# A change to a kernel

A Trainium2 kernel in Tile for eight cores. Each change is traced through the code before it is run; then its result is given, and at the end why.

## The inputs

From the reference program:

~~~python
D_MODEL = 1024
BATCH = 1
SEQ = 1024
DEPTH = 1
D_MIX = D_MODEL
EPS = 1e-6
NEG = -1e30
FORCE = 1e6
F_FLOOR = 1e-30
NSA_HEADS = 8
NSA_KV_GROUPS = 2
NSA_HD = 64
CMP_LEN = 32
CMP_STRIDE = 16
CMP_HID = 256
SEL_BLOCK = 64
SEL_TOPK = 16
SEL_QBLOCK = 32
WINDOW = 512
WIN_QBLOCK = 128
HG_HEADS = 4
HG_DK = 128
HG_DV = 128
HG_CHUNK = 64
D_FF = 2752
NSA_WIDTH = NSA_HEADS * NSA_HD
HG_WIDTH = HG_HEADS * HG_DV
KV_W = NSA_KV_GROUPS * NSA_HD
IN_SIZES = (NSA_WIDTH, KV_W, KV_W, KV_W, KV_W, KV_W, KV_W, NSA_HEADS * 3,
            HG_HEADS * HG_DK, HG_HEADS * HG_DK, HG_WIDTH, HG_WIDTH)
IN_COLS = sum(IN_SIZES)
IN_SPLITS = tuple(int(v) for v in np.cumsum(IN_SIZES)[:-1])
kernel_name = "hymba_nsa_hgrn2_macaron_alibi"
_drawn_inputs = setup_float32
def setup_float32(seed: int = 0) -> dict:
    key = jax.random.key(0)
    ks = jax.random.split(key, 20)
    nrm = lambda k, shape, s: jax.random.normal(k, shape, jnp.float32) * s
    gain = lambda k, shape: 1.0 + 0.02 * jax.random.normal(k, shape, jnp.float32)
    L = DEPTH
    return {
        "x": jax.random.normal(ks[0], (BATCH, SEQ, D_MODEL), jnp.float32),
        "ffn1_norm": gain(ks[1], (L, D_MODEL)),
        "ffn1_w_gu": nrm(ks[2], (L, D_MODEL, 2 * D_FF), D_MODEL ** -0.5),
        "ffn1_w_down": nrm(ks[3], (L, D_FF, D_MODEL), D_FF ** -0.5),
        "mix_norm": gain(ks[4], (L, D_MODEL)),
        "w_in": nrm(ks[5], (L, D_MODEL, IN_COLS), D_MODEL ** -0.5),
        "cmp_pos_k": nrm(ks[6], (L, CMP_LEN, NSA_HD), 0.02),
        "cmp_pos_v": nrm(ks[7], (L, CMP_LEN, NSA_HD), 0.02),
        "cmp_k_w1": nrm(ks[8], (L, CMP_LEN * NSA_HD, CMP_HID), (CMP_LEN * NSA_HD) ** -0.5),
        "cmp_k_w2": nrm(ks[9], (L, CMP_HID, NSA_HD), CMP_HID ** -0.5),
        "cmp_v_w1": nrm(ks[10], (L, CMP_LEN * NSA_HD, CMP_HID), (CMP_LEN * NSA_HD) ** -0.5),
        "cmp_v_w2": nrm(ks[11], (L, CMP_HID, NSA_HD), CMP_HID ** -0.5),
        "hgrn_lower_bound": nrm(ks[12], (L, HG_HEADS * HG_DK), 0.1),
        "hgrn_out_norm": gain(ks[13], (L, HG_DV)),
        "w_out": nrm(ks[14], (L, D_MIX, D_MODEL), D_MIX ** -0.5),
        "ffn2_norm": gain(ks[15], (L, D_MODEL)),
        "ffn2_w_gu": nrm(ks[16], (L, D_MODEL, 2 * D_FF), D_MODEL ** -0.5),
        "ffn2_w_down": nrm(ks[17], (L, D_FF, D_MODEL), D_FF ** -0.5),
        "final_norm": gain(ks[18], (D_MODEL,)),
    }
def setup_float32(seed=0):
    import zlib
    import numpy as np
    out = dict(_drawn_inputs(seed))
    spreads = {}
    factors = {'ffn1_norm': 5.719,
     'mix_norm': 4.62,
     'cmp_pos_k': 200.0,
     'cmp_pos_v': 200.0,
     'hgrn_out_norm': 19.886,
     'ffn2_norm': 21.707,
     'final_norm': 24.589}
    for name, (base, spread) in spreads.items():
        noise = np.random.default_rng([zlib.crc32(name.encode()), seed]).standard_normal(out[name].shape)
        drawn = base * np.exp(spread * noise) if base else spread * noise
        out[name] = __import__('jax').numpy.asarray(drawn.astype(out[name].dtype))
    for name, factor in factors.items():
        out[name] = (out[name] * factor).astype(out[name].dtype)
    return out
def setup_inputs():
    return {k: jnp.asarray(v).astype(jnp.bfloat16) for k, v in setup_float32(0).items()}
~~~

## The kernel

This version passes the check below. Parts that the changes do not touch are left out, as marked.

~~~python
import numpy as np
import ml_dtypes
import concourse.bass as bass
from concourse import mybir
from concourse.replica_groups import CoreAddress, get_cc_xor_peer_info, get_dma_mask_from_physical, logical_to_physical_core_id
F32 = mybir.dt.float32
BF = mybir.dt.bfloat16
U8 = mybir.dt.uint8
ACT = mybir.ActivationFunctionType
OP = mybir.AluOpType
AX = mybir.AxisListType
GROUPS = [list(range(8))]
D = 1024
FF = 2752
EPS = 1e-6
LOG_FLOOR = float(np.log(np.float32(1e-30)))
LEVELS = (64, 32, 16, 8, 4, 2, 1)
BIG = -1e30
AUG = 98
def input_shard_spec():
    return {"x": (None, ("core_a", "core_b"), None)}
def _bf(a):
    return np.ascontiguousarray(np.asarray(a, np.float32)).astype(ml_dtypes.bfloat16)
def _constants():
    i = np.arange(128)
    ident = np.eye(128)
# ... lines 27 to 51 left out
    for l, h in enumerate(LEVELS):
        lm[:, l] = (s // (2 * h) == t // (2 * h)) & (s % (2 * h) < h) & (t % (2 * h) >= h)
    lm[:, len(LEVELS)] = s == t
    return _bf(cb), _bf(aug), _bf(slope), flag, lm
def kernel(tc, ins, outs):
    nc = tc.nc
# ... lines 58 to 62 left out
    lm_d = nc.inline_tensor(lm_np, name="lmd")
    x, out = ins["x"], outs[0]
    w_in = ins["w_in"][0]
    with (
        tc.sbuf_pool(name="const", bufs=1) as cp,
        tc.sbuf_pool(name="w", bufs=8) as wp,
        tc.sbuf_pool(name="dn", bufs=3) as dp,
        tc.sbuf_pool(name="act", bufs=1) as ap,
        tc.sbuf_pool(name="tmp", bufs=2) as tp,
        tc.sbuf_pool(name="pt", bufs=6) as ptp,
        tc.psum_pool(name="mm", bufs=4) as pm,
        tc.psum_pool(name="big", bufs=2) as pb,
    ):
        pid = nc.sync.partition_id()
        half = pid % 2
        def after(inst, target, sync=True):
            cls = mybir.DependencyClass.Sync if sync else mybir.DependencyClass.NoSync
            tc.add_manual_dep(inst.ins, target.ins.name, mybir.DependencyInfo(cls, mybir.DependencyReason.DATA), reason="order")
            return inst
        def bank(name, dt=F32, cols=512, tag="mm"):
            return pm.tile([128, cols], dt, name=name, tag=tag, bufs=1 if tag == "hg" else 3)
        cb = cp.tile([128, 896], BF, name="cb")
        nc.sync.dma_start(out=cb[:, 0:128], in_=cb_d[:, 0:128])
        xr = [ap.tile([128, D], BF, name=f"xr{t}", tag=f"xr{t}") for t in range(2)]
        nc.sync.dma_start(out=xr[0][:], in_=x[0, bass.ds(half * 128, 128), :])
        nc.sync.dma_start(out=xr[1][:], in_=x[0, bass.ds(128 - half * 128, 128), :])
        ident2 = cp.tile([128, 128], BF, name="ident2")
        nc.vector.tensor_scalar(ident2[:], cb[:, 0:128], 2.0, None, OP.mult)
        identh = cp.tile([128, 128], BF, name="identh")
        nc.vector.tensor_scalar(identh[:], cb[:, 0:128], 0.5, None, OP.mult)
        ident, m_diag, m_win = cb[:, 0:128], cb[:, 128:256], cb[:, 256:384]
        m_cmp = cb[:, 384:896].rearrange("p (i c) -> p i c", c=64)
        gn = cp.tile([8, 128], BF, name="gn")
        nc.sync.dma_start(out=gn[:], in_=ins["ffn1_norm"][0].rearrange("(a b) -> a b", b=128))
        mhalf = cp.tile([128, 8], F32, name="mhalf")
        nc.gpsimd.memset(mhalf[:], -0.5)
        zeros = cp.tile([128, 128], F32, name="zeros")
        gps = bank("gps", BF, 1024)
        nc.tensor.transpose(gps[:, 0:8], gn[:], ident[0:8, 0:8])
        gT = cp.tile([128, 8], F32, name="gT")
        nc.vector.tensor_copy(gT[:], gps[:, 0:8])
        def rstd_of(ss, n, scale):
            v = tp.tile([128, 8], F32, name="rv", tag="rv")
            nc.vector.tensor_scalar(v[:, :n], ss, scale, EPS, OP.mult, OP.add)
            r = tp.tile([128, 8], F32, name="rr", tag="rr")
            nc.gpsimd.tensor_tensor(r[:, :n], v[:, :n], mhalf[:, :n], OP.pow)
            return r
        def norm_T(src, g_idx, dst, make_half=None, eps=EPS, gain=None):
            ss = tp.tile([128, 2], F32, name="ss", tag="ss")
            v = tp.tile([128, 2], F32, name="v", tag="v")
            for n in range(2):
                if make_half:
                    make_half(n)
                junk = tp.tile([128, 512], BF, name="junk", tag="junk")
                nc.scalar.activation(junk[:], src[:, n * 512:(n + 1) * 512], ACT.Square, accum_out=ss[:, n: n + 1])
                if n == 0:
                    nc.vector.tensor_scalar(v[:, 0:1], ss[:, 0:1], 1.0 / D, eps, OP.mult, OP.add)
                else:
                    nc.vector.scalar_tensor_tensor(v[:, 1:2], ss[:, 1:2], 1.0 / D, v[:, 0:1], OP.mult, OP.add)
            r = tp.tile([128, 1], F32, name="rn", tag="rn")
            nc.gpsimd.tensor_tensor(r[:], v[:, 1:2], mhalf[:, 0:1], OP.pow)
            if dst is None:
                return r
            xn = tp.tile([128, D], BF, name="xn", tag="xn")
            for j in range(2):
                sl = slice(j * 512, (j + 1) * 512)
                if gain is None:
                    last = nc.vector.tensor_scalar(xn[:, sl], src[:, sl], r[:, 0:1], None, OP.mult)
                else:
                    last = nc.vector.scalar_tensor_tensor(xn[:, sl], src[:, sl], r[:, 0:1], gain[:, sl], OP.mult, OP.mult)
            for j in range(2):
                ps = bank("trp", BF, 1024)
                for k in range(4):
                    nc.tensor.transpose(ps[:, k * 128:(k + 1) * 128], xn[:, (4 * j + k) * 128:(4 * j + k + 1) * 128], ident)
                if gain is not None:
                    (nc.vector.tensor_copy if j else nc.scalar.copy)(dst[:, 4 * j: 4 * j + 4, :], ps[:, 0:512].rearrange("p (k r) -> p k r", r=128))
                    continue
                nc.vector.tensor_tensor(
                    dst[:, 4 * j: 4 * j + 4, :],
                    ps[:, 0:512].rearrange("p (k r) -> p k r", r=128),
                    gT[:, g_idx * 8 + 4 * j: g_idx * 8 + 4 * j + 4].unsqueeze(2).broadcast_to([128, 4, 128]),
                    OP.mult,
                )
            return last
        FH = FF // 2
        CH = [256, 256, 512, 352]
        w_gu, w_down = ins["ffn1_w_gu"][0], ins["ffn1_w_down"][0]
        gu1, dn1 = [], []
        def load_gu1(c):
            pair = []
            for s in range(2):
                t = wp.tile([128, 8, 512], BF, name="wgu", tag="w")
                nc.sync.dma_start(out=t[:, :, : CH[c]], in_=w_gu[:, bass.ds(half * FH + (s * FF + sum(CH[:c])), CH[c])].rearrange("(k p) c -> p k c", p=128))
                pair.append(t)
            gu1.append(pair)
        def load_dn1(j):
            t = dp.tile([128, 4, D], BF, name="wdn", tag="dn")
            n = 4 if j < 2 else 2
            nc.sync.dma_start(out=t[:, :n, :], in_=w_down[bass.ds(half * FH + 512 * j, n * 128), :].rearrange("(k p) c -> p k c", p=128))
            if j == 2:
                nc.sync.dma_start(out=t[:96, 2, :], in_=w_down[bass.ds(half * FH + 1280, 96), :])
            dn1.append(t)
        load_gu1(0)
# ... lines 166 to 171 left out
        mgain = cp.tile([128, D], BF, name="mgain", tag="gain")
        nc.sync.dma_start(out=mgain[:], in_=ins["mix_norm"][:, :].broadcast_to([128, D]))
        xT = ap.tile([128, 8, 256], BF, name="xT", tag="pta2")
        for t in range(2):
            normed = norm_T(xr[t][:], 0, xT[:, :, t * 128:(t + 1) * 128])
        after(nc.gpsimd.memset(zeros[:], 0.0), normed)
        yo = pb.tile([128, D], F32, name="yo", tag="big")
        yp = pb.tile([128, D], F32, name="yp", tag="big")
        acts = ap.tile([128, 11, 256], BF, name="acts", tag="pta1")
        def down1(y, t, tile_):
            w = 96 if t == 10 else 128
            for n in range(2):
                nc.tensor.matmul(y[:, n * 512:(n + 1) * 512], acts[:w, t, tile_ * 128:(tile_ + 1) * 128],
                                 dn1[t // 4][:w, t % 4, n * 512:(n + 1) * 512], start=(t == 0), stop=(t == 10))
        def own_half(n, t0, t1):
            sl = slice(n * 512, (n + 1) * 512)
            for t in range(t0, t1):
                w = 96 if t == 10 else 128
                nc.tensor.matmul(yo[:, sl], acts[:w, t, 0:128], dn1[t // 4][:w, t % 4, sl], start=False, stop=False)
        for n in range(2):
            nc.tensor.matmul(yo[:, n * 512:(n + 1) * 512], ident2[:], xr[0][:, n * 512:(n + 1) * 512], start=True, stop=False)
        t = 0
        for c in range(4):
            for i in range((CH[c] + 127) // 128):
                w = min(128, CH[c] - 128 * i)
                ps = bank("gu")
                for s in range(2):
                    for k in range(8):
                        nc.tensor.matmul(ps[:w, s * 256:(s + 1) * 256], gu1[c][s][:, k, i * 128: i * 128 + w], xT[:, k, :], start=(k == 0), stop=(k == 7))
                sg = tp.tile([128, 512], F32, name="sg", tag="sg")
                nc.scalar.activation(sg[:w, 0:256], ps[:w, 0:256], ACT.Silu)
                nc.vector.tensor_tensor(acts[:w, t, :], sg[:w, 0:256], ps[:w, 256:512], OP.mult)
                if t > 0:
                    down1(yp, t - 1, 1)
# ... lines 206 to 209 left out
        ysend = ap.tile([128, D], BF, name="ysend", tag="ysend")
        yrecv = ap.tile([128, D], BF, name="yrecv", tag="yrecv")
        nc.vector.tensor_copy(ysend[:, 0:512], yp[:, 0:512])
        nc.scalar.copy(ysend[:, 512:1024], yp[:, 512:1024])
        with tc.collective(replica_groups=GROUPS, shared_outs=[yrecv[:]], sems=1, stream="pair") as cc:
            for arm in tc.SwitchCoreId([mybir.EngineType.Pool], n=128):
                peer = get_cc_xor_peer_info(arm.logical, 1, node_id_4=arm.node_id_4)
                cc.remote_dma(yrecv[:], ysend[:], remote_sem=cc.sems[0], pid=peer.peer_pid, routing_id=peer.peer_routing_id, dma_engine_mask=peer.peer_dma_mask)
            cc.wait_inc(cc.sems[0], 16, acquire=[yrecv[:]])
        own_half(0, 7, 11)
        own_half(1, 0, 11)
        mine = ap.tile([128, 8, 128], BF, name="mine", tag="mine")
        peer_in = []
        for n in range(2):
            sl = slice(n * 512, (n + 1) * 512)
            peer_in.append(nc.tensor.matmul(yo[:, sl], ident, yrecv[:, sl], start=False, stop=True))
        norm_T(yo, 1, mine, eps=4 * EPS, gain=mgain)
        h1hi = ap.tile([128, D], BF, name="h1hi")
        nc.scalar.copy(h1hi[:], yo[:])
        h1lo = ap.tile([128, D], BF, name="h1lo", tag="pta2")
        nc.vector.tensor_tensor(h1lo[:], yo[:], h1hi[:], OP.subtract)
        got_peer = peer_in[0]
        def cols(c0, n):
            return w_in[:, c0: c0 + n].rearrange("(k p) c -> p k c", p=128)
        wkv = wp.tile([128, 8, 512], BF, name="wkv", tag="w")
        for g in range(2):
            for j, c0 in enumerate((512, 640, 768, 1024)):
                nc.sync.dma_start(out=wkv[:, :, g * 256 + 64 * j: g * 256 + 64 * j + 64], in_=cols(c0 + 64 * g, 64))
        wq = wp.tile([128, 8, 512], BF, name="wq", tag="w")
        nc.sync.dma_start(out=wq[:], in_=cols(0, 512))
        wv = wp.tile([128, 8, 512], BF, name="wv", tag="w")
        for g in range(2):
            for j, c0 in enumerate((896, 1152)):
                nc.sync.dma_start(out=wv[:, :, g * 128 + 64 * j: g * 128 + 64 * j + 64], in_=cols(c0 + 64 * g, 64))
        nc.sync.dma_start(out=wv[:, :, 256:280], in_=cols(1280, 24))
        whq, whg, whf, whi = [wp.tile([128, 8, 512], BF, name="wh", tag="w") for _ in range(4)]
        nc.sync.dma_start(out=cb[:, 128:896], in_=cb_d[:, 128:896])
        w2 = cp.tile([128, 4, 64], BF, name="w2")
        posr = cp.tile([32, 128], BF, name="posr")
# ... lines 249 to 251 left out
        q_aug = ap.tile([128, 1024], BF, name="q_aug")
        after(nc.gpsimd.memset(q_aug[:], 0.0), normed)
        nc.sync.dma_start(out=q_aug[64:66, :], in_=slope_d[bass.ds(pid, 1)].rearrange("a b c -> (a b) c"))
        k_aug = [ap.tile([128, 64 if b == 0 else 1024], BF, name=f"k_aug{b}") for b in range(3)]
        for b in range(3):
            nc.sync.dma_start(out=k_aug[b][64:98, :], in_=aug_d[:, b, 0: k_aug[b].shape[1]])
        flag = cp.tile([128, 2, 7, 4], F32, name="flag")
        nc.sync.dma_start(out=flag[:].rearrange("p a j h -> p (a j h)"), in_=flag_d[bass.ds(pid, 1)].rearrange("a p c -> (a p) c"))
        lm = cp.tile([128, 8, 128], U8, name="lm")
        nc.sync.dma_start(out=lm[:], in_=lm_d[:, :, :])
        onorm = cp.tile([128, 128], BF, name="onorm")
# ... lines 263 to 265 left out
        w1 = [wp.tile([128, 16, 256], BF, name="w1", tag="w") for _ in range(2)]
        def load_w1(j, gate):
            nm = ("cmp_k_w1", "cmp_v_w1")[j]
            for u in range(2):
                p0 = 64 * (u ^ j)
                after(nc.sync.dma_start(out=w1[j][p0: p0 + 64], in_=ins[nm][0][u * 1024:(u + 1) * 1024, :].rearrange("(l d) c -> d l c", d=64)), gate)
        PF = 518
        pg = ap.tile([128, 2, 8, PF], BF, name="pg", tag="allr")
# ... lines 274 to 277 left out
        def proj_T(w, n=4):
            ps = bank("pj")
            for j in range(n):
                for k in range(8):
                    m = nc.tensor.matmul(ps[:, j * 128:(j + 1) * 128], w[:, k, j * 128:(j + 1) * 128], mine[:, k, :], start=(k == 0), stop=(k == 7))
                    if j == 0 and k == 0:
                        first = m
            return ps, first, m
        def proj_rows(w, m=512):
            ps = bank("pr")
            for k in range(8):
                mm = nc.tensor.matmul(ps[:, 0:m], mine[:, k, :], w[:, k, 0:m], start=(k == 0), stop=(k == 7))
                if k == 0:
                    first = mm
            return ps, first, mm
        def chain(fn, prev, *a):
            ps, first, last_ = fn(*a)
            if prev is not None:
                after(first, prev, sync=False)
            return ps, last_
        ps, pe = chain(proj_T, None, wkv)
        nc.vector.tensor_copy(pay[:, 0:4, 128:384], ps[:, 0:256].unsqueeze(1).broadcast_to([128, 4, 256]))
        nc.scalar.copy(pay[:, 4:8, 128:384], ps[:, 256:512].unsqueeze(1).broadcast_to([128, 4, 256]))
        ps, pe = chain(proj_rows, pe, wv, 280)
# ... lines 302 to 307 left out
        ps, pe = chain(proj_T, pe, wq)
        nc.vector.tensor_scalar(pay[0:64, 0::2, 0:128], ps[0:64, :].rearrange("p (a c) -> p a c", c=128), 0.125, None, OP.mult)
        nc.scalar.mul(pay[0:64, 1::2, 0:128], ps[64:128, :].rearrange("p (a c) -> p a c", c=128), 0.125)
        with tc.collective(replica_groups=GROUPS, shared_outs=[got], sems=1, stream="qkv") as cc:
            inc = cc.remote_dma_broadcast_einops(got, pay, remote_sem=cc.sems[0], rearrange="R P S F -> S P R F")
            cc.wait_inc(cc.sems[0], inc, acquire=[got])
        zq, pe = chain(proj_T, pe, whq)
        zg, pe = chain(proj_rows, pe, whg)
        zf, pe = chain(proj_T, pe, whf)
        zv, pe = chain(proj_rows, pe, whi)
        qs = ap.tile([128, 512], BF, name="qs")
        silus.append(nc.scalar.activation(qs[:], zq[:], ACT.Silu))
        gh = ap.tile([128, 4, 128], F32, name="gh")
        silus.append(nc.scalar.activation(gh[:].rearrange("p a b -> p (a b)"), zg[:], ACT.Silu))
        nc.gpsimd.tensor_tensor(gh[:], gh[:], onorm[:].unsqueeze(1).broadcast_to([128, 4, 128]), OP.mult)
        vo = ap.tile([128, 512], BF, name="vo")
        nc.vector.tensor_copy(vo[:], zv[:])
        lf = ap.tile([128, 512], F32, name="lf", tag="lf")
        ko = ap.tile([128, 512], BF, name="ko")
        e = tp.tile([128, 512], F32, name="e", tag="d")
# ... lines 328 to 332 left out
        after(first_exp, tab, sync=False)
# ... lines 334 to 338 left out
        bo = ap.tile([128, 512], F32, name="bo")
# ... lines 340 to 343 left out
        upay = ap.tile([128, 516], BF, name="upay")
        ke = ap.tile([128, 512], BF, name="ke")
# ... lines 346 to 350 left out
        keT = ap.tile([128, 512], BF, name="keT")
        ps = bank("t4", BF, 1024, "hg")
# ... lines 353 to 359 left out
        ugot = ap.tile([128, 8, 516], BF, name="ugot", tag="ugot")
        with tc.collective(replica_groups=GROUPS, shared_outs=[ugot[:]], sems=1, stream="u") as cc:
            inc = cc.remote_dma_broadcast_einops(ugot[:], upay[:], remote_sem=cc.sems[0], repeat="R p f -> S p R f")
            cc.wait_inc(cc.sems[0], inc, acquire=[ugot[:]])
        qb = ap.tile([128, 4, 128], BF, name="qb")
        nc.scalar.activation(qb[:].rearrange("p a b -> p (a b)"), bo[:], ACT.Exp)
        nc.vector.tensor_tensor(qb[:].rearrange("p a b -> p (a b)"), qb[:].rearrange("p a b -> p (a b)"), qs[:], OP.mult)
        stk = [ap.tile([128, 1040], BF, name=f"stk{j}", tag=("stk0", "pta1")[j]) for j in range(2)]
# ... lines 368 to 374 left out
        def blocks(t, p0=0):
            return t[p0: p0 + 64, 0:1024].rearrange("p (r c) -> p r c", c=128)
# ... lines 377 to 384 left out
        gates = ap.tile([128, 8, 3], F32, name="gates")
# ... lines 386 to 389 left out
        for j in range(2):
            t = dp.tile([128, 4, D], BF, name="wo", tag="dn")
            after(nc.sync.dma_start(out=t[:], in_=ins["w_out"][0][j * 512:(j + 1) * 512, :].rearrange("(k p) c -> p k c", p=128)), got_qkv)
            wo.append(t)
        hsum = tp.tile([128, 4, 64], F32, name="hsum", tag="sg")
        ones1 = cp.tile([1, 64], BF, name="ones1")
        after(nc.gpsimd.memset(ones1[:], 1.0), normed)
        vc1 = ap.tile([64, 65], BF, name="vc1")
        after(nc.gpsimd.memset(vc1[:], 1.0), normed)
        ptc = ap.tile([64, 1024], BF, name="ptc", tag="stk0")
        def cmp_hidden(s):
            hid = bank("hid")
            for hh in range(2):
                for l in range(16):
                    nc.tensor.matmul(hid[:, hh * 65:(hh + 1) * 65], w1[s][:, l, hh * 128: hh * 128 + 128],
                                     stk[s][:, l: l + 16 * 64 + 1: 16], start=(l == 0), stop=(l == 15))
            hid4 = hid[:, 0:130].rearrange("p (a c) -> p a c", c=65)
            hb = tp.tile([128, 2, 1], F32, name="hb", tag="hb")
            nc.vector.tensor_copy(hb[:], hid4[:, :, 64:65])
            nc.vector.tensor_tensor(hsum[:, 2 * s: 2 * s + 2, :], hid4[:, :, 0:64], hb[:].broadcast_to([128, 2, 64]), OP.add)
        def cmp_attend():
            hg4 = tp.tile([128, 4, 64], BF, name="hg4", tag="hg4")
            nc.scalar.activation(hg4[:], hsum[:], ACT.Gelu_apprx_tanh)
            kvp = bank("kvp")
            for hh in range(2):
                nc.tensor.matmul(kvp[0:64, 0:64], w2[:, hh, :], hg4[:, hh, :], start=(hh == 0), stop=(hh == 1))
            for hh in range(2):
                nc.tensor.matmul(kvp[0:64, 64:128], hg4[:, 2 + hh, :], w2[:, 2 + hh, :], start=(hh == 0), stop=(hh == 1))
            nc.vector.tensor_copy(k_aug[0][0:64, :], kvp[0:64, 0:64])
            nc.vector.tensor_copy(vc1[:, 0:64], kvp[0:64, 64:128])
            ps = bank("s1c")
            for i in range(8):
                nc.tensor.matmul(ps[:, i * 64:(i + 1) * 64], q_aug[0:66, i * 128:(i + 1) * 128], k_aug[0][0:66, :], start=True, stop=False)
                nc.tensor.matmul(ps[:, i * 64:(i + 1) * 64], ident, m_cmp[:, i, :], start=False, stop=True)
            mc = tp.tile([128, 8], F32, name="mc", tag="mc")
            nc.vector.tensor_reduce(mc[:], ps[:].rearrange("p (i c) -> p i c", c=64), AX.X, OP.max)
            nmc = tp.tile([128, 8], BF, name="nmc", tag="nmc")
            nc.vector.tensor_scalar(nmc[:], mc[:], -1e20, -1.0, OP.max, OP.mult)
            ps = bank("mtc", BF, 1024)
            for i in range(8):
                nc.tensor.transpose(ps[0:1, i * 128:(i + 1) * 128], nmc[:, i: i + 1], ident)
            mrow = tp.tile([1, 1024], BF, name="mrow", tag="mrow", bufs=1)
            nc.scalar.copy(mrow[:], ps[0:1, :])
            for n in range(2):
                ps = bank("s2c")
                sl = slice(n * 512, (n + 1) * 512)
                nc.tensor.matmul(ps[0:64, :], k_aug[0][0:66, :], q_aug[0:66, sl], start=True, stop=False)
                nc.tensor.matmul(ps[0:64, :], ones1[:], mrow[:, sl], start=False, stop=False)
                for j in range(4):
                    nc.tensor.matmul(ps[0:64, j * 128:(j + 1) * 128], m_cmp[:, 4 * n + j, :], ident, start=False, stop=(j == 3))
                nc.scalar.activation(ptc[:, sl], ps[0:64, :], ACT.Exp)
        mx = ap.tile([128, 8, 2], F32, name="mx")
        nmx = ap.tile([128, 8, 2], BF, name="nmx")
        opay = ap.tile([128, 8, 64], BF, name="opay")
        def lo_of(b, i):
            return 0 if b == 1 else max(0, i - 4)
        def attend(ip):
            i0 = 2 * ip
            for i in (i0, i0 + 1):
                qi = q_aug[0:66, i * 128:(i + 1) * 128]
                for b in (1, 2):
                    lo = lo_of(b, i)
                    n = (i + 1 - lo) * 128
                    ps = pb.tile([128, 1024], F32, name="s1", tag="big")
                    for c0 in range(0, n, 512):
                        c1 = min(n, c0 + 512)
                        tail = c1 == n
                        win = b == 2 and i >= 4 and c0 == 0
                        nc.tensor.matmul(ps[:, c0:c1], qi, k_aug[b][0:66, lo * 128 + c0: lo * 128 + c1], start=True, stop=not (tail or win))
                        if win:
                            nc.tensor.matmul(ps[:, 0:128], ident, m_win, start=False, stop=not tail)
                        if tail:
                            nc.tensor.matmul(ps[:, n - 128:n], ident, m_diag, start=False, stop=True)
                    nc.vector.tensor_reduce(mx[:, i, b - 1: b], ps[:, 0:n], AX.X, OP.max)
            ii = slice(i0, i0 + 2)
            nc.vector.tensor_scalar(nmx[:, ii], mx[:, ii], -1e20, -1.0, OP.max, OP.mult)
            ps = bank("mt", BF, 1024)
            for j in range(2):
                nc.tensor.transpose(ps[0:2, j * 128:(j + 1) * 128], nmx[:, i0 + j, :], ident)
            nc.vector.tensor_copy(q_aug[96:98, i0 * 128: i0 * 128 + 256], ps[0:2, 0:256])
            yield
            pt = {}
            for i in (i0, i0 + 1):
                qi = q_aug[0:AUG, i * 128:(i + 1) * 128]
                for b in (1, 2):
                    lo = lo_of(b, i)
                    t = ptp.tile([128, 1024], BF, name="pt", tag="pt")
                    for k0 in range(lo, i + 1, 4):
                        k1 = min(i + 1, k0 + 4)
                        ps = bank("s2")
                        for kt in range(k0, k1):
                            o = ps[:, (kt - k0) * 128:(kt - k0 + 1) * 128]
                            extra = m_diag if kt == i else m_win if (b == 2 and kt == i - 4) else None
                            nc.tensor.matmul(o, k_aug[b][0:AUG, kt * 128:(kt + 1) * 128], qi, start=True, stop=extra is None)
                            if extra is not None:
                                nc.tensor.matmul(o, extra, ident, start=False, stop=True)
                        nc.scalar.activation(t[:, (k0 - lo) * 128:(k1 - lo) * 128], ps[:, 0:(k1 - k0) * 128], ACT.Exp)
                    pt[b, i] = t
            yield
            ps = bank("pvo")
            for j, i in enumerate((i0, i0 + 1)):
                c0 = 195 * j
                nc.tensor.matmul(ps[:, c0: c0 + 65], ptc[:, i * 128:(i + 1) * 128], vc1[:], start=True, stop=True)
                for b in (1, 2):
                    lo = lo_of(b, i)
                    for kt in range(lo, i + 1):
                        nc.tensor.matmul(ps[:, c0 + b * 65: c0 + b * 65 + 65], pt[b, i][:, (kt - lo) * 128:(kt - lo + 1) * 128],
                                         got[:, kt, 384 + 65 * (b - 1): 449 + 65 * (b - 1)], start=(kt == lo), stop=(kt == i))
            p4 = ps[:, 0:390].rearrange("p (a b d) -> p a b d", b=3, d=65)
            f = tp.tile([128, 2, 3], F32, name="f", tag="f")
# ... lines 500 to 502 left out
            oa = tp.tile([128, 2, 3, 64], F32, name="oa", tag="oa")
# ... lines 504 to 507 left out
        atb = ap.tile([128, 4, 128], BF, name="atb")
        after(nc.gpsimd.memset(atb[:], 0.0), normed)
        def level(l):
            aps = bank("aps", tag="hg")
            a3 = aps[:].rearrange("p (c t) -> p c t", t=128)
            if l < len(LEVELS):
                h = LEVELS[l]
                b4 = bo[:].rearrange("p (n two h) -> p n two h", two=2, h=h)
                d = tp.tile([128, 512], F32, name="d", tag="d")
                d4 = d[:].rearrange("p (n two h) -> p n two h", two=2, h=h)
                ref = b4[:, :, 0, h - 1: h].broadcast_to([128, 256 // h, h])
                nc.gpsimd.tensor_tensor(d4[:, :, 1, :], b4[:, :, 1, :], ref, OP.subtract)
                nc.gpsimd.tensor_tensor(d4[:, :, 0, :], ref, b4[:, :, 0, :], OP.subtract)
                z = tp.tile([128, 512], BF, name="z", tag="z")
                nc.scalar.activation(z[:], d[:], ACT.Exp)
                z4 = z[:].rearrange("p (n two h) -> p n two h", two=2, h=h)
                q4 = qs[:].rearrange("p (n two h) -> p n two h", two=2, h=h)
                k4 = ko[:].rearrange("p (n two h) -> p n two h", two=2, h=h)
                nc.vector.tensor_tensor(z4[:, :, 1, :], z4[:, :, 1, :], q4[:, :, 1, :], OP.mult)
                nc.vector.tensor_tensor(z4[:, :, 0, :], z4[:, :, 0, :], k4[:, :, 0, :], OP.mult)
                lhs, rhs = z, z
            else:
                lhs, rhs = ko, qs
            for c in range(4):
                sl = slice(c * 128, c * 128 + 128)
                nc.tensor.matmul(aps[:, sl], lhs[:, sl], rhs[:, sl], start=True, stop=True)
            if l < 2:
                h = LEVELS[l]
                for s0 in range(0, 128, 2 * h):
                    nc.vector.tensor_copy(atb[s0: s0 + h, :, s0 + h: s0 + 2 * h], a3[s0: s0 + h, :, s0 + h: s0 + 2 * h])
            else:
                nc.vector.copy_predicated(atb[:], lm[:, l, :].unsqueeze(1).broadcast_to([128, 4, 128]), a3)
        def states():
            wj = tp.tile([128, 7, 4], F32, name="wj", tag="wj")
            ej = tp.tile([128, 7, 4], F32, name="ej", tag="ej")
            got_u = nc.gpsimd.tensor_tensor(ej[:], ugot[:, 0:7, 512:516], flag[:, 0], OP.mult)
            nc.gpsimd.tensor_tensor(ej[:], ej[:], flag[:, 1], OP.add)
            nc.gpsimd.memset(wj[:, 6, :], 1.0)
            for j in range(5, -1, -1):
                nc.gpsimd.tensor_tensor(wj[:, j, :], wj[:, j + 1, :], ej[:, j + 1, :], OP.mult)
            nc.gpsimd.tensor_tensor(wj[:], wj[:], flag[:, 0], OP.mult)
            qw = []
            for j in range(7):
                if j % 2 == 0:
                    qt = ap.tile([128, 2, 4, 128], BF, name=f"qw{j}", tag=("xr1", "yrecv", "ysend", "qw6")[j // 2])
                nc.gpsimd.tensor_tensor(qt[:, j % 2], qb[:], wj[:, j, :].unsqueeze(2).broadcast_to([128, 4, 128]), OP.mult)
                qw.append(qt[:, j % 2])
            return got_u, qw
        mixT = ap.tile([128, 8, 128], BF, name="mixT", tag="xr0")
        def mix_T(src, k0):
            ps = bank("mtp", BF, 1024)
            for k in range(4):
                nc.tensor.transpose(ps[:, k * 128:(k + 1) * 128], src[:, k * 128:(k + 1) * 128], ident)
            return nc.vector.tensor_copy(mixT[:, k0: k0 + 4, :], ps[:, 0:512].rearrange("p (k r) -> p k r", r=128))
        def hgrn_out():
            ops = bank("ops", tag="hg")
            for c in range(4):
                sl = slice(c * 128, c * 128 + 128)
                nc.tensor.matmul(ops[:, sl], atb[:, c, :], vo[:, sl], start=True, stop=False)
                for j in range(7):
                    nc.tensor.matmul(ops[:, sl], qw[j][:, c, :], ugot[:, j, sl], start=False, stop=(j == 6))
            oss = tp.tile([128, 4], F32, name="oss", tag="oss")
            for c in range(4):
                osq = tp.tile([128, 128], BF, name="osq", tag="osq")
                nc.scalar.activation(osq[:], ops[:, c * 128:(c + 1) * 128], ACT.Square, accum_out=oss[:, c: c + 1])
            rs = rstd_of(oss[:], 4, 1.0 / 128)
            nc.gpsimd.tensor_tensor(gh[:], gh[:], rs[:, 0:4].unsqueeze(2).broadcast_to([128, 4, 128]), OP.mult)
            mixh = ap.tile([128, 512], BF, name="mixh")
            nc.vector.tensor_tensor(mixh[:].rearrange("p (c t) -> p c t", t=128), ops[:].rearrange("p (c t) -> p c t", t=128), gh[:], OP.mult)
            return mixh
        def qk_max(ip):
            next(steps[ip])
        def probs(ip):
            next(steps[ip])
        def values(ip):
            next(steps[ip], None)
        steps = [attend(ip) for ip in range(4)]
        qk_max(3)
        cmp_hidden(0)
        level(0)
        cmp_hidden(1)
        qk_max(2)
        cmp_attend()
        level(1)
        level(2)
        probs(3)
        qk_max(1)
        qk_max(0)
        level(3)
        values(3)
        level(4)
        got_u, qw = states()
        level(5)
        probs(2)
        level(6)
        values(2)
        level(7)
        probs(1)
        mixh = hgrn_out()
        values(1)
        probs(0)
        values(0)
        mix_T(mixh, 4)
        nc.scalar.preload_act_table(ACT.Silu)
        ogot = ap.tile([128, 8, 64], BF, name="ogot")
        with tc.collective(replica_groups=GROUPS, shared_outs=[ogot[:]], sems=1, stream="o") as cc:
            inc = cc.remote_dma_broadcast_einops(ogot[:], opay[:], remote_sem=cc.sems[0], rearrange="R P S F -> S P R F")
            cc.wait_inc(cc.sems[0], inc, acquire=[ogot[:]])
        ym = pb.tile([128, D], F32, name="ym", tag="big")
        def out_proj(k0, first):
            for n in range(2):
                for k in range(k0, k0 + 4):
                    nc.tensor.matmul(ym[:, n * 512:(n + 1) * 512], mixT[:, k, :], wo[k // 4][:, k % 4, n * 512:(n + 1) * 512],
                                     start=False, stop=(not first and k == k0 + 3))
        for n in range(2):
            for part in (h1hi, h1lo):
                nc.tensor.matmul(ym[:, n * 512:(n + 1) * 512], identh[:], part[:, n * 512:(n + 1) * 512], start=(part is h1hi), stop=False)
        out_proj(4, True)
        got_o = mix_T(ogot[:].rearrange("p r d -> p (r d)"), 0)
        out_proj(0, False)
        h2 = ap.tile([128, D], F32, name="h2", tag="pta2")
        NB = 6
        BW = [512, 512, 512, 512, 512, 192]
        def ffn_loads(w_gu, w_down):
            gu, dn = [], []
            for b in range(NB):
                pair = []
                gate = got_u if b < 3 else got_o
                for s in range(2):
                    t = wp.tile([128, 8, 512], BF, name="wgu", tag="w")
                    c0 = s * FF + b * 512
                    after(nc.sync.dma_start(out=t[:, :, : BW[b]], in_=w_gu[:, c0: c0 + BW[b]].rearrange("(k p) c -> p k c", p=128)), gate)
                    pair.append(t)
                gu.append(pair)
                t = dp.tile([128, 4, D], BF, name="wdn", tag="dn")
                nfull = BW[b] // 128
                gate = got_u if b < 1 else got_o
                after(nc.sync.dma_start(out=t[:, :nfull, :], in_=w_down[b * 512: b * 512 + nfull * 128, :].rearrange("(k p) c -> p k c", p=128)), gate)
                if BW[b] % 128:
                    after(nc.sync.dma_start(out=t[:64, nfull, :], in_=w_down[b * 512 + nfull * 128:, :]), gate)
                dn.append(t)
            return gu, dn
        def ffn(hT, loads):
            gu, dn = loads
            y = pb.tile([128, D], F32, name="y", tag="big")
            for b in range(NB):
                widths = [min(128, BW[b] - 128 * i) for i in range((BW[b] + 127) // 128)]
                ps = []
                for s in range(2):
                    p = bank("gu", tag=("mm", "hg")[s])
                    for i, w in enumerate(widths):
                        for k in range(8):
                            nc.tensor.matmul(p[:w, i * 128:(i + 1) * 128], gu[b][s][:, k, i * 128: i * 128 + w], hT[:, k, :], start=(k == 0), stop=(k == 7))
                    ps.append(p)
                a = tp.tile([128, 4, 128], BF, name="a", tag="a")
                sg = tp.tile([128, 512], F32, name="sg", tag="sg")
                spans = [(128, 0, 512)] if BW[b] == 512 else [(128, 0, 128), (64, 128, 256)]
                for np_, c0, c1 in spans:
                    nc.scalar.activation(sg[:np_, c0:c1], ps[0][:np_, c0:c1], ACT.Silu)
                    nc.vector.tensor_tensor(a[:].rearrange("p i r -> p (i r)")[:np_, c0:c1], sg[:np_, c0:c1], ps[1][:np_, c0:c1], OP.mult)
                order = [(i, n) for i in range(len(widths)) for n in range(2)] if b < NB - 2 else [(i, n) for n in range(2) for i in range(len(widths))]
                for i, n in order:
                        w = widths[i]
                        nc.tensor.matmul(y[:, n * 512:(n + 1) * 512], a[:w, i, :], dn[b][:w, i, n * 512:(n + 1) * 512],
                                         start=(b == 0 and i == 0), stop=(b == NB - 1 and i == len(widths) - 1))
            return y
        fgain = cp.tile([128, D], BF, name="fgain", tag="gain")
        after(nc.sync.dma_start(out=fgain[:], in_=ins["ffn2_norm"][:, :].broadcast_to([128, D])), got_u)
        hT2 = ap.tile([128, 8, 128], BF, name="hT2", tag="mine")
        normed2 = norm_T(ym, 2, hT2, gain=fgain)
        nc.vector.tensor_copy(h2[:], ym[:])
        y2 = ffn(hT2, ffn_loads(ins["ffn2_w_gu"][0], ins["ffn2_w_down"][0]))
        fnorm = cp.tile([128, D], BF, name="fnorm", tag="gain")
        after(nc.sync.dma_start(out=fnorm[:], in_=ins["final_norm"][:].unsqueeze(0).broadcast_to([128, D])), normed2)
        h3 = ap.tile([128, D], F32, name="h3", tag="ugot")
        def h3_half(n):
            sl = slice(n * 512, (n + 1) * 512)
            nc.vector.scalar_tensor_tensor(h3[:, sl], y2[:, sl], 0.5, h2[:, sl], OP.mult, OP.add)
        r = norm_T(h3, 2, None, h3_half)
        nc.vector.tensor_tensor(h3[:], h3[:], fnorm[:], OP.mult)
        res = ap.tile([128, D], BF, name="res", tag="ysend")
        nc.vector.tensor_scalar(res[:], h3[:], r[:, 0:1], None, OP.mult)
        allr = ap.tile([128, 8, D], BF, name="allr", tag="allr")
        after(nc.gpsimd.memset(allr[:], 0.0), normed2)
        with tc.collective(replica_groups=GROUPS, shared_outs=[allr[:]], sems=8, stream="fin") as cc:
            for arm in tc.SwitchCoreId([mybir.EngineType.Pool], n=128):
                rank = arm.logical % 8
                src_p = logical_to_physical_core_id(arm.logical, arm.node_id_4)
                dst_p = logical_to_physical_core_id(arm.logical - rank, arm.node_id_4)
                dst = CoreAddress.from_physical(dst_p)
                cc.remote_dma(allr[:, rank, :], res[:], remote_sem=cc.sems[rank], pid=dst.pnc, routing_id=dst.rid, dma_engine_mask=get_dma_mask_from_physical(src_p, dst_p))
                if rank == 0:
                    for s in range(8):
                        sp = logical_to_physical_core_id(arm.logical + s, arm.node_id_4)
                        cc.wait_inc(cc.sems[s], get_dma_mask_from_physical(sp, dst_p).bit_count(), acquire=[allr[:, s, :]])
        for s in range(8):
            nc.sync.dma_start(out=out[0, s * 128:(s + 1) * 128, :], in_=allr[:, s, :])
~~~

## The check

Each version is built for the chip and then run in the instruction-level simulator with its race detector on. The run must end, and the outputs must be finite and agree with the reference within bounds. A version can fail by a data race, a semaphore race, a deadlock, NaN or inf, wrong values, a read of memory that it has not written, or a refusal by the build. The simulator fills memory that was never written with NaN and refuses most reads of bytes that still belong to an earlier tile. Tile gives a tile its slot at its first write; tiles of one tag take their slots in the order in which the code first writes them, while other ready work may be reordered; a deadlock over slots is found when the kernel is built.

## Change 1, to the kernel above

~~~diff
--- before.py
+++ after.py
@@ -69,12 +69,10 @@
         tc.sbuf_pool(name="dn", bufs=3) as dp,
         tc.sbuf_pool(name="act", bufs=1) as ap,
         tc.sbuf_pool(name="tmp", bufs=2) as tp,
-        tc.sbuf_pool(name="pt", bufs=6) as ptp,
+        tc.sbuf_pool(name="pt", bufs=1) as ptp,
         tc.psum_pool(name="mm", bufs=4) as pm,
         tc.psum_pool(name="big", bufs=2) as pb,
     ):
-        pid = nc.sync.partition_id()
-        half = pid % 2
         def after(inst, target, sync=True):
             cls = mybir.DependencyClass.Sync if sync else mybir.DependencyClass.NoSync
             tc.add_manual_dep(inst.ins, target.ins.name, mybir.DependencyInfo(cls, mybir.DependencyReason.DATA), reason="order")
@@ -83,31 +81,31 @@
             return pm.tile([128, cols], dt, name=name, tag=tag, bufs=1 if tag == "hg" else 3)
         cb = cp.tile([128, 896], BF, name="cb")
         nc.sync.dma_start(out=cb[:, 0:128], in_=cb_d[:, 0:128])
-        xr = [ap.tile([128, D], BF, name=f"xr{t}", tag=f"xr{t}") for t in range(2)]
-        nc.sync.dma_start(out=xr[0][:], in_=x[0, bass.ds(half * 128, 128), :])
-        nc.sync.dma_start(out=xr[1][:], in_=x[0, bass.ds(128 - half * 128, 128), :])
+        xs = [ap.tile([128, D], BF, name=f"xs{t}", tag=f"xs{t}") for t in range(2)]
+        for t in range(2):
+            nc.sync.dma_start(out=xs[t][:], in_=x[0, t * 128:(t + 1) * 128, :])
+        gain1 = ap.tile([128, D], BF, name="gain1", tag="ugot")
+        nc.scalar.dma_start(out=gain1[:], in_=ins["ffn1_norm"][:, :].broadcast_to([128, D]))
+        pid = nc.sync.partition_id()
+        half = pid % 2
+        vhalf = nc.vector.partition_id() % 2
+        shalf = nc.scalar.partition_id() % 2
         ident2 = cp.tile([128, 128], BF, name="ident2")
         nc.vector.tensor_scalar(ident2[:], cb[:, 0:128], 2.0, None, OP.mult)
         identh = cp.tile([128, 128], BF, name="identh")
         nc.vector.tensor_scalar(identh[:], cb[:, 0:128], 0.5, None, OP.mult)
         ident, m_diag, m_win = cb[:, 0:128], cb[:, 128:256], cb[:, 256:384]
         m_cmp = cb[:, 384:896].rearrange("p (i c) -> p i c", c=64)
-        gn = cp.tile([8, 128], BF, name="gn")
-        nc.sync.dma_start(out=gn[:], in_=ins["ffn1_norm"][0].rearrange("(a b) -> a b", b=128))
         mhalf = cp.tile([128, 8], F32, name="mhalf")
         nc.gpsimd.memset(mhalf[:], -0.5)
         zeros = cp.tile([128, 128], F32, name="zeros")
-        gps = bank("gps", BF, 1024)
-        nc.tensor.transpose(gps[:, 0:8], gn[:], ident[0:8, 0:8])
-        gT = cp.tile([128, 8], F32, name="gT")
-        nc.vector.tensor_copy(gT[:], gps[:, 0:8])
         def rstd_of(ss, n, scale):
             v = tp.tile([128, 8], F32, name="rv", tag="rv")
             nc.vector.tensor_scalar(v[:, :n], ss, scale, EPS, OP.mult, OP.add)
             r = tp.tile([128, 8], F32, name="rr", tag="rr")
             nc.gpsimd.tensor_tensor(r[:, :n], v[:, :n], mhalf[:, :n], OP.pow)
             return r
-        def norm_T(src, g_idx, dst, make_half=None, eps=EPS, gain=None):
+        def norm_T(src, dst, gain, make_half=None, eps=EPS):
             ss = tp.tile([128, 2], F32, name="ss", tag="ss")
             v = tp.tile([128, 2], F32, name="v", tag="v")
             for n in range(2):
@@ -126,23 +124,12 @@
             xn = tp.tile([128, D], BF, name="xn", tag="xn")
             for j in range(2):
                 sl = slice(j * 512, (j + 1) * 512)
-                if gain is None:
-                    last = nc.vector.tensor_scalar(xn[:, sl], src[:, sl], r[:, 0:1], None, OP.mult)
-                else:
-                    last = nc.vector.scalar_tensor_tensor(xn[:, sl], src[:, sl], r[:, 0:1], gain[:, sl], OP.mult, OP.mult)
+                last = nc.vector.scalar_tensor_tensor(xn[:, sl], src[:, sl], r[:, 0:1], gain[:, sl], OP.mult, OP.mult)
             for j in range(2):
                 ps = bank("trp", BF, 1024)
                 for k in range(4):
                     nc.tensor.transpose(ps[:, k * 128:(k + 1) * 128], xn[:, (4 * j + k) * 128:(4 * j + k + 1) * 128], ident)
-                if gain is not None:
-                    (nc.vector.tensor_copy if j else nc.scalar.copy)(dst[:, 4 * j: 4 * j + 4, :], ps[:, 0:512].rearrange("p (k r) -> p k r", r=128))
-                    continue
-                nc.vector.tensor_tensor(
-                    dst[:, 4 * j: 4 * j + 4, :],
-                    ps[:, 0:512].rearrange("p (k r) -> p k r", r=128),
-                    gT[:, g_idx * 8 + 4 * j: g_idx * 8 + 4 * j + 4].unsqueeze(2).broadcast_to([128, 4, 128]),
-                    OP.mult,
-                )
+                (nc.vector.tensor_copy if j else nc.scalar.copy)(dst(j) if callable(dst) else dst[:, 4 * j: 4 * j + 4, :], ps[:, 0:512].rearrange("p (k r) -> p k r", r=128))
             return last
         FH = FF // 2
         CH = [256, 256, 512, 352]
@@ -173,7 +160,12 @@
         nc.sync.dma_start(out=mgain[:], in_=ins["mix_norm"][:, :].broadcast_to([128, D]))
         xT = ap.tile([128, 8, 256], BF, name="xT", tag="pta2")
         for t in range(2):
-            normed = norm_T(xr[t][:], 0, xT[:, :, t * 128:(t + 1) * 128])
+            def block(j, t=t):
+                h = vhalf if j else shalf
+                return xT[:, 4 * j: 4 * j + 4, bass.ds(h * 128 if t == 0 else 128 - h * 128, 128)]
+            normed = norm_T(xs[t][:], block, gain1)
+        xr = ap.tile([128, D], BF, name="xr", tag="xr")
+        nc.sync.dma_start(out=xr[:], in_=x[0, bass.ds(half * 128, 128), :])
         after(nc.gpsimd.memset(zeros[:], 0.0), normed)
         yo = pb.tile([128, D], F32, name="yo", tag="big")
         yp = pb.tile([128, D], F32, name="yp", tag="big")
@@ -189,7 +181,7 @@
                 w = 96 if t == 10 else 128
                 nc.tensor.matmul(yo[:, sl], acts[:w, t, 0:128], dn1[t // 4][:w, t % 4, sl], start=False, stop=False)
         for n in range(2):
-            nc.tensor.matmul(yo[:, n * 512:(n + 1) * 512], ident2[:], xr[0][:, n * 512:(n + 1) * 512], start=True, stop=False)
+            nc.tensor.matmul(yo[:, n * 512:(n + 1) * 512], ident2[:], xr[:, n * 512:(n + 1) * 512], start=True, stop=False)
         t = 0
         for c in range(4):
             for i in range((CH[c] + 127) // 128):
@@ -223,7 +215,7 @@
         for n in range(2):
             sl = slice(n * 512, (n + 1) * 512)
             peer_in.append(nc.tensor.matmul(yo[:, sl], ident, yrecv[:, sl], start=False, stop=True))
-        norm_T(yo, 1, mine, eps=4 * EPS, gain=mgain)
+        norm_T(yo, mine, mgain, eps=4 * EPS)
         h1hi = ap.tile([128, D], BF, name="h1hi")
         nc.scalar.copy(h1hi[:], yo[:])
         h1lo = ap.tile([128, D], BF, name="h1lo", tag="pta2")
@@ -469,11 +461,15 @@
             nc.vector.tensor_copy(q_aug[96:98, i0 * 128: i0 * 128 + 256], ps[0:2, 0:256])
             yield
             pt = {}
+            n_all = sum(i + 1 - lo_of(b, i) for i in (i0, i0 + 1) for b in (1, 2)) * 128
+            pall = ptp.tile([128, n_all], BF, name="pt", tag=f"pt{ip % 2}")
+            off = 0
             for i in (i0, i0 + 1):
                 qi = q_aug[0:AUG, i * 128:(i + 1) * 128]
                 for b in (1, 2):
                     lo = lo_of(b, i)
-                    t = ptp.tile([128, 1024], BF, name="pt", tag="pt")
+                    t = pall[:, off: off + (i + 1 - lo) * 128]
+                    off += (i + 1 - lo) * 128
                     for k0 in range(lo, i + 1, 4):
                         k1 = min(i + 1, k0 + 4)
                         ps = bank("s2")
@@ -549,11 +545,11 @@
             qw = []
             for j in range(7):
                 if j % 2 == 0:
-                    qt = ap.tile([128, 2, 4, 128], BF, name=f"qw{j}", tag=("xr1", "yrecv", "ysend", "qw6")[j // 2])
+                    qt = ap.tile([128, 2, 4, 128], BF, name=f"qw{j}", tag=("xs1", "yrecv", "ysend", "xr")[j // 2])
                 nc.gpsimd.tensor_tensor(qt[:, j % 2], qb[:], wj[:, j, :].unsqueeze(2).broadcast_to([128, 4, 128]), OP.mult)
                 qw.append(qt[:, j % 2])
             return got_u, qw
-        mixT = ap.tile([128, 8, 128], BF, name="mixT", tag="xr0")
+        mixT = ap.tile([128, 8, 128], BF, name="mixT", tag="xs0")
         def mix_T(src, k0):
             ps = bank("mtp", BF, 1024)
             for k in range(4):
@@ -584,28 +580,28 @@
         steps = [attend(ip) for ip in range(4)]
         qk_max(3)
         cmp_hidden(0)
+        probs(3)
+        qk_max(2)
+        cmp_hidden(1)
         level(0)
-        cmp_hidden(1)
-        qk_max(2)
+        level(1)
+        qk_max(1)
         cmp_attend()
-        level(1)
         level(2)
-        probs(3)
-        qk_max(1)
+        level(3)
+        probs(2)
+        values(3)
+        got_u, qw = states()
         qk_max(0)
-        level(3)
-        values(3)
         level(4)
-        got_u, qw = states()
         level(5)
-        probs(2)
+        values(2)
         level(6)
-        values(2)
         level(7)
         probs(1)
         mixh = hgrn_out()
+        probs(0)
         values(1)
-        probs(0)
         values(0)
         mix_T(mixh, 4)
         nc.scalar.preload_act_table(ACT.Silu)
@@ -665,16 +661,25 @@
                 for np_, c0, c1 in spans:
                     nc.scalar.activation(sg[:np_, c0:c1], ps[0][:np_, c0:c1], ACT.Silu)
                     nc.vector.tensor_tensor(a[:].rearrange("p i r -> p (i r)")[:np_, c0:c1], sg[:np_, c0:c1], ps[1][:np_, c0:c1], OP.mult)
-                order = [(i, n) for i in range(len(widths)) for n in range(2)] if b < NB - 2 else [(i, n) for n in range(2) for i in range(len(widths))]
-                for i, n in order:
-                        w = widths[i]
+                def down(n, b=b, a=a, widths=widths):
+                    for i, w in enumerate(widths):
                         nc.tensor.matmul(y[:, n * 512:(n + 1) * 512], a[:w, i, :], dn[b][:w, i, n * 512:(n + 1) * 512],
                                          start=(b == 0 and i == 0), stop=(b == NB - 1 and i == len(widths) - 1))
+                if b < NB - 2:
+                    down(0)
+                    down(1)
+                elif b == NB - 2:
+                    down(0)
+                    later = down
+                else:
+                    down(0)
+                    later(1)
+                    down(1)
             return y
         fgain = cp.tile([128, D], BF, name="fgain", tag="gain")
         after(nc.sync.dma_start(out=fgain[:], in_=ins["ffn2_norm"][:, :].broadcast_to([128, D])), got_u)
         hT2 = ap.tile([128, 8, 128], BF, name="hT2", tag="mine")
-        normed2 = norm_T(ym, 2, hT2, gain=fgain)
+        normed2 = norm_T(ym, hT2, fgain)
         nc.vector.tensor_copy(h2[:], ym[:])
         y2 = ffn(hT2, ffn_loads(ins["ffn2_w_gu"][0], ins["ffn2_w_down"][0]))
         fnorm = cp.tile([128, D], BF, name="fnorm", tag="gain")
@@ -683,10 +688,15 @@
         def h3_half(n):
             sl = slice(n * 512, (n + 1) * 512)
             nc.vector.scalar_tensor_tensor(h3[:, sl], y2[:, sl], 0.5, h2[:, sl], OP.mult, OP.add)
-        r = norm_T(h3, 2, None, h3_half)
-        nc.vector.tensor_tensor(h3[:], h3[:], fnorm[:], OP.mult)
+        r = norm_T(h3, None, None, h3_half)
+        hf = ap.tile([128, D], F32, name="hf", tag="pta1")
         res = ap.tile([128, D], BF, name="res", tag="ysend")
-        nc.vector.tensor_scalar(res[:], h3[:], r[:, 0:1], None, OP.mult)
+        for n in range(2):
+            sl = slice(n * 512, (n + 1) * 512)
+            nc.vector.tensor_tensor(hf[:, sl], h3[:, sl], fnorm[:, sl], OP.mult)
+        for n in range(2):
+            sl = slice(n * 512, (n + 1) * 512)
+            nc.vector.tensor_scalar(res[:, sl], hf[:, sl], r[:, 0:1], None, OP.mult)
         allr = ap.tile([128, 8, D], BF, name="allr", tag="allr")
         after(nc.gpsimd.memset(allr[:], 0.0), normed2)
         with tc.collective(replica_groups=GROUPS, shared_outs=[allr[:]], sems=8, stream="fin") as cc:
@@ -695,10 +705,13 @@
                 src_p = logical_to_physical_core_id(arm.logical, arm.node_id_4)
                 dst_p = logical_to_physical_core_id(arm.logical - rank, arm.node_id_4)
                 dst = CoreAddress.from_physical(dst_p)
-                cc.remote_dma(allr[:, rank, :], res[:], remote_sem=cc.sems[rank], pid=dst.pnc, routing_id=dst.rid, dma_engine_mask=get_dma_mask_from_physical(src_p, dst_p))
+                if rank > 0:
+                    cc.remote_dma(allr[:, rank, :], res[:], remote_sem=cc.sems[rank], pid=dst.pnc, routing_id=dst.rid, dma_engine_mask=get_dma_mask_from_physical(src_p, dst_p))
                 if rank == 0:
-                    for s in range(8):
+                    cc.wait_entry_barrier(synchronizes=[])
+                    for s in range(1, 8):
                         sp = logical_to_physical_core_id(arm.logical + s, arm.node_id_4)
                         cc.wait_inc(cc.sems[s], get_dma_mask_from_physical(sp, dst_p).bit_count(), acquire=[allr[:, s, :]])
-        for s in range(8):
+        nc.sync.dma_start(out=out[0, 0:128, :], in_=res[:])
+        for s in range(1, 8):
             nc.sync.dma_start(out=out[0, s * 128:(s + 1) * 128, :], in_=allr[:, s, :])
~~~

### Trace

1. The hunks in order.
 - The pt pool goes from `bufs=6` to `bufs=1`, and `partition_id` moves down.
 - `xs0`/`xs1` load fixed row blocks. `gain1` takes tag `ugot`, and `vhalf` and `shalf` are new registers.
 - `gn`, `gps` and `gT` go. `norm_T` gets a new signature, multiplies the gain before the transpose, and accepts a callable `dst`.
 - `xT` is written at a run-time column, and `xr` is one tile loaded later.
 - `attend` uses one `pall` tile per step, tag `pt0` or `pt1`.
 - The qw and mixT tags become `xs1`, `xr` and `xs0`. The schedule of steps is reordered.
 - `ffn` defers block 4's second half. `hf` takes tag `pta1`.
 - In the last collective rank 0 no longer sends to itself. It calls `wait_entry_barrier`, and output rows 0 to 127 come from `res`.

2. Input order. Before, columns 0:128 of `xT` held rows `half*128` and columns 128:256 the other block. Now t=0 goes to `h * 128` and t=1 to `128 - h * 128`. With h=0 the starts are 0 and 128; with h=1 rows 0:128 land at 128 and rows 128:256 at 0. The core's own block is at 0 in both cases, and all 256 columns get written. The largest end is 256, so nothing runs out of bounds.

3. Do the registers belong to the engines that use them? `nc.vector.tensor_copy if j else nc.scalar.copy` puts j=1 on Vector and j=0 on Scalar, and `h = vhalf if j else shalf` chooses alike. The bf16 write goes to SBUF at a multiple of 256 bytes, which is element aligned. The 4-byte PSUM write rule does not apply, since PSUM is only read here.

4. Can two run-time writes race with a reader? For k 0:4 both writers are Scalar, and for k 4:8 both are Vector. The Trainium skill calls these queues strict FIFO, and Tile adds the semaphores from each access to the matmul reading `xT[:, k, :]`. Treating the unknown column range as the whole tile only adds waits.

5. The new gain path. `gain1` is written by a Scalar-queue DMA with the row broadcast on the source side. It is read as `gain[:, sl]`, SBUF bf16, beside SBUF `src` and the fp32 scalar `r[:, 0:1]`; all three start at partition 0. Later calls match the signature `(src, dst, gain, make_half, eps)`: `norm_T(yo, mine, mgain, eps=4 * EPS)`, `norm_T(ym, hT2, fgain)`, and `norm_T(h3, None, None, h3_half)`, which returns at `if dst is None`. In that last call the gain is never indexed. The other two keep the arithmetic they had.

6. Who used the removed names? `gT` served only the `gain is None` branch, whose one caller was the first norm. `gps` held a turn of tag `mm` and released it after one copy; its removal leaves three slots rotating. The only printed reader of `xr[0]` is the `ident2` matmul, which now reads `xr[:, ...]`, loaded from rows `half*128`. That is the same block.

7. Tag `ugot`: `gain1` (2048 bytes), then `ugot` (8256), then `h3` (4096). Can a peer write `ugot` while `gain1` is still read? `shared_outs=[ugot[:]]` makes `ugot` the slot's next tile, behind the release of `gain1`. Furthermore the u payload follows the FFN, the pair exchange and the qkv broadcast. Every core must have contributed its own q/k/v for `got` to complete. What orders the peer is the collective's ready signal, tied to this core's slot. `allr`, reusing the slot of `pg`, has the same form.

8. Tag `xr`: its tile is read by the two first yo matmuls, then qw6 takes the slot. Tags `xs0` and `xs1` are last read in `norm_T`, long before mixT and qw0. Sizes are 2048 bytes each, replacing xr0, xr1 and qw6.

9. Probability tiles. For ip=3, i=6 gives 7+5 and i=7 gives 8+5, so 25 blocks, 3200 columns, 6400 bytes in `pt1`. For ip=2, 5+5+6+5=21 blocks make 2688 columns, 5376 bytes in `pt0`. The sum is 11776 bytes against six slots of 2048, 12288, so space shrinks. For i=7, b=2: lo=3, k0=3 writes columns 0:512 and k0=7 writes 512:640, width 640 exactly. `off` ends at 3200. The readers index `(kt - lo) * 128` inside the same slice.

10. Does one slot per tag deadlock? Order: probs(3) takes pt1, probs(2) takes pt0, values(3) frees pt1, values(2) frees pt0, probs(1) takes pt1, probs(0) takes pt0, values(1), values(0). Each slot is freed earlier in code than its next first write, and the freeing step needs nothing after it.

11. The moved steps. probs(3) follows qk_max(3), which writes q_aug rows 96:98 in columns 768:1024. qk_max(2), (1) and (0) each precede their probs. values(3), the first reader of `ptc` and `vc1`, follows cmp_attend. `ptc` shares `stk0` with stk[0], whose last reader cmp_hidden(0) precedes it. states() precedes hgrn_out, and levels 0 to 7 keep their order, so the copies and predicated writes into `atb` are unchanged. The `hg` bank is held by one user at a time. Lines of `attend` at 500 to 507 are left out; the diff leaves them alone.

12. The FFN. At b=4, `down(0)` runs and `later` binds b=4, its `a` and widths by default arguments. At b=5: down(0), later(1), down(1). For n=1 the order is b=0..3, 4, 5, with start at b=0, i=0 and stop at b=5, i=1 last. Both `a` tiles fit `bufs=2`, and two dn tiles fit three slots. h3_half(0) may read bank n=0 while later(1) writes the other bank. Does that collide? 512 fp32 fill exactly one 2 KiB bank, so the halves are separate banks.

13. The tail. `hf` is 4096 bytes in a slot sized by acts, 5632; stk1's readers are done. `hf` halves are both written before `res` reads them. Tag `ysend` runs ysend, qw4, res; hgrn_out's reads of qw4 come earlier.

14. The collective. Ranks 1 to 7 send to `allr[:, rank, :]` on rank 0 with `sems[rank]`; rank 0 waits on sems 1..7, one sender each, so no increment meets two waits. sems[0] has neither increment nor wait. The dropped self-send also dropped rank 0's place to pass the entry barrier; `cc.wait_entry_barrier(synchronizes=[])` stands in. An empty list is reasonable since rank 0 writes no remote memory here. Other ranks output the zeros of the memset, as written memory. `res` reaches rows 0:128 by a tracked DMA.

15. No step found a fault. The riskiest new access is the run-time column write into `xT`, closed by the `vhalf`/`shalf` choice matching the engine; next is the explicit barrier, whose builder rules are not printed. The forecast is a pass.

Verdict before the run: it passes the check (chance of passing: 82 in 100).

### Result

The version passed the check.

## Why change 1 passed

A near version deadlocked:

~~~text
concourse.bass_interp.DeadlockException: Deadlock detected!
Tile pt_1306 (needed by I-1312, InstActivation from kernel.py::478) is waiting for a slot of tag 'pt' (without tag= or offset=, a tile's tag is its name) of pool 'pt' (bufs=6); all of that tag's slots are held by pt_1038, pt_1051, pt_1063, pt_1077, pt_1283, pt_1294.
Tile s2_1326 (needed by I-1327, InstMatmult from kernel.py::475) is waiting for a slot of tag 'mm' of pool 'mm' (bufs=3); all of that tag's slots are held by s2_1307, s2_1313, s2_1319.
If the tiles on a line above must be live at the same time, raise bufs= for their tag or give some of them another tag.
[cut]
~~~

From that version to this one:

~~~diff
--- before.py
+++ after.py
@@ -70,5 +70,5 @@
         tc.sbuf_pool(name="act", bufs=1) as ap,
         tc.sbuf_pool(name="tmp", bufs=2) as tp,
-        tc.sbuf_pool(name="pt", bufs=6) as ptp,
+        tc.sbuf_pool(name="pt", bufs=1) as ptp,
         tc.psum_pool(name="mm", bufs=4) as pm,
         tc.psum_pool(name="big", bufs=2) as pb,
@@ -462,9 +462,13 @@
             yield
             pt = {}
+            n_all = sum(i + 1 - lo_of(b, i) for i in (i0, i0 + 1) for b in (1, 2)) * 128
+            pall = ptp.tile([128, n_all], BF, name="pt", tag=f"pt{ip % 2}")
+            off = 0
             for i in (i0, i0 + 1):
                 qi = q_aug[0:AUG, i * 128:(i + 1) * 128]
                 for b in (1, 2):
                     lo = lo_of(b, i)
-                    t = ptp.tile([128, 1024], BF, name="pt", tag="pt")
+                    t = pall[:, off: off + (i + 1 - lo) * 128]
+                    off += (i + 1 - lo) * 128
                     for k0 in range(lo, i + 1, 4):
                         k1 = min(i + 1, k0 + 4)
@@ -705,4 +709,5 @@
                     cc.remote_dma(allr[:, rank, :], res[:], remote_sem=cc.sems[rank], pid=dst.pnc, routing_id=dst.rid, dma_engine_mask=get_dma_mask_from_physical(src_p, dst_p))
                 if rank == 0:
+                    cc.wait_entry_barrier(synchronizes=[])
                     for s in range(1, 8):
                         sp = logical_to_physical_core_id(arm.logical + s, arm.node_id_4)
~~~

The easiest place to break is the new order `probs(2)`, then `values(3)`. Two generations of probabilities are now live at once, and each generation makes four (i, b) pieces.

The near version kept `t = ptp.tile([128, 1024], BF, name="pt", tag="pt")` with `bufs=6`, so eight tiles were first written, in code order, before any release. Its message shows six held and `pt_1306` waiting. By the order of first writes, four are from ip=3 and two from ip=2, with `pt_1306` the third of ip=2. The three `mm` slots held s2 tiles, and `s2_1326` waited behind them. `values(3)` needs its `pvo` tile from that same tag, and it is first written later in the code, so the release could not come.

The rule is stated with the check: a slot is given at a tile's first write, and tiles of one tag are first written in code order.

Here `pall = ptp.tile([128, n_all], BF, name="pt", tag=f"pt{ip % 2}")` gives ip=3 `pt1` and ip=2 `pt0`. `values(3)` then frees `pt1` before `probs(1)`, and `values(2)` frees `pt0` before `probs(0)`. The slots take 6400 + 5376 = 11776 bytes, against 12288 for six old tiles.

The kernel before the change had the old tile line too; with `values(3)` before `probs(2)`, only four tiles were first written there, in code order, before a release.

On a chip. No chip run of this version is shown, and a pass in the simulator leaves that open.

The trace in hindsight. The forecast was right. Step 10 decided it by walking both tags through every `probs` and `values`; step 9's counts of 25 and 21 blocks hold on recount.

Step 6 is false: "The only printed reader of `xr[0]` is the `ident2` matmul". The first norm also read it through `norm_T(xr[t][:], 0, ...)`; that read now goes to `xs[t]`, so nothing breaks.

Steps 7 and 14 rested partly on guesses: how the ready signal is tied to the slot, and that an empty `synchronizes` list suffices. The pass shows only that the simulator reported no fault at either. Step 14's sentence that the other ranks output the memset's zeros holds only from row 128 on: on ranks 1 to 7, rows 0:128 are written from that rank's own `res`. The near version stopped at the build, so it shows nothing about the barrier line.

To carry over. When a reordering lets one step's tiles be produced before the previous step's are consumed, count the tiles of each tag first written before the first release against `bufs`, and check whether the releasing step needs a slot of another tag that is already backed up.
